# A change to a kernel

A Trainium2 kernel in Tile. Each change is traced through the code before it is run; then its result is given, and at the end why.

## The reference

~~~python
import math
import jax, jax.numpy as jnp
from jax import lax
import numpy as np
D_MODEL = 2048
BATCH = 1
SEQ = 1024
DEPTH = 1
ATT_HEADS = 8
ATT_QK_DIM = 64
ATT_V_DIM = 2 * ATT_QK_DIM
D_ATT = ATT_HEADS * ATT_V_DIM
D_ATT_QK = ATT_HEADS * 2 * ATT_QK_DIM
Q_BLOCK = 128
D_SSM = D_MODEL // 2
SSM_GROUP = 16
SSM_GROUPS = D_SSM // SSM_GROUP
SSM_STATE = 64
DT_MIN = 1e-3
DT_MAX = 1e-1
IN_SIZES = (D_ATT_QK, D_ATT_QK, D_ATT, D_ATT, D_SSM, D_SSM, D_MODEL, D_MODEL)
N_IN = sum(IN_SIZES)
RMS_EPS = 1e-6
kernel_name = "hybrid_diffattn_s5_gated_block"
def rms_norm(x, gain):
    xf = x.astype(jnp.float32)
    y = xf * lax.rsqrt(jnp.mean(xf * xf, axis=-1, keepdims=True) + RMS_EPS)
    return (y * gain.astype(jnp.float32)).astype(x.dtype)
def lambda_init_fn(layer_idx):
    return 0.8 - 0.6 * math.exp(-0.3 * layer_idx)
def diff_attention(q, k, v, lam):
    bsz, seq = q.shape[0], q.shape[1]
    n_blocks = seq // Q_BLOCK
    scale = ATT_QK_DIM ** -0.5
    q_blocks = q.reshape(bsz, n_blocks, Q_BLOCK, ATT_HEADS, 2, ATT_QK_DIM).swapaxes(0, 1)
    k_pos = jnp.arange(seq)
    def one_block(args):
        q_blk, blk = args
        s = jnp.einsum('bqhcd,bkhcd->bhcqk', q_blk, k).astype(jnp.float32) * scale
        q_pos = blk * Q_BLOCK + jnp.arange(Q_BLOCK)
        causal = k_pos[None, :] <= q_pos[:, None]
        s = jnp.where(causal, s, -jnp.inf)
        p = jax.nn.softmax(s, axis=-1)
        w = p[:, :, 0] - lam * p[:, :, 1]
        return jnp.einsum('bhqk,bkhe->bqhe', w.astype(v.dtype), v)
    out = lax.map(one_block, (q_blocks, jnp.arange(n_blocks)))
    return out.swapaxes(0, 1).reshape(bsz, seq, ATT_HEADS, ATT_V_DIM)
def s5_branch(u, lam_re, lam_im, log_dt, b_re, b_im, c_re, c_im, d_skip, w_glu, b_glu):
    f32 = jnp.float32
    bsz, seq, _ = u.shape
    uf = u.astype(f32).reshape(bsz, seq, SSM_GROUPS, SSM_GROUP)
    dt = jnp.exp(log_dt.astype(f32))[:, None]
    lr = lam_re.astype(f32)
    li = lam_im.astype(f32)
    mag = jnp.exp(lr * dt)
    ab_re = mag * jnp.cos(li * dt)
    ab_im = mag * jnp.sin(li * dt)
    nr = ab_re - 1.0
    ni = ab_im
    den = lr * lr + li * li
    coef_re = (nr * lr + ni * li) / den
    coef_im = (ni * lr - nr * li) / den
    br = b_re.astype(f32)
    bi = b_im.astype(f32)
    bb_re = coef_re[..., None] * br - coef_im[..., None] * bi
    bb_im = coef_re[..., None] * bi + coef_im[..., None] * br
    bu_re = jnp.einsum('bsgc,gpc->bsgp', uf, bb_re)
    bu_im = jnp.einsum('bsgc,gpc->bsgp', uf, bb_im)
    a_re = jnp.broadcast_to(ab_re[None, None], (1, seq, SSM_GROUPS, SSM_STATE))
    a_im = jnp.broadcast_to(ab_im[None, None], (1, seq, SSM_GROUPS, SSM_STATE))
    def combine(e1, e2):
        a1r, a1i, b1r, b1i = e1
        a2r, a2i, b2r, b2i = e2
        return (a2r * a1r - a2i * a1i,
                a2r * a1i + a2i * a1r,
                a2r * b1r - a2i * b1i + b2r,
                a2r * b1i + a2i * b1r + b2i)
    _, _, xs_re, xs_im = lax.associative_scan(combine, (a_re, a_im, bu_re, bu_im), axis=1)
    y = (jnp.einsum('bsgp,gcp->bsgc', xs_re, c_re.astype(f32))
         - jnp.einsum('bsgp,gcp->bsgc', xs_im, c_im.astype(f32)))
    y = y.reshape(bsz, seq, D_SSM) + d_skip.astype(f32) * u.astype(f32)
    y = jax.nn.gelu(y.astype(u.dtype))
    return y * jax.nn.sigmoid(y @ w_glu + b_glu)
def setup_inputs(seed: int = 0) -> dict:
    key = jax.random.key(seed)
    ks = jax.random.split(key, 24)
    f32 = jnp.float32
    L = DEPTH
    def nrm(k, shape, std):
        return jax.random.normal(k, shape, f32) * std
    n_idx = jnp.arange(SSM_STATE, dtype=f32)
    lam_re = -0.5 + nrm(ks[10], (L, SSM_GROUPS, SSM_STATE), 0.01)
    lam_im = math.pi * n_idx[None, None, :] + nrm(ks[11], (L, SSM_GROUPS, SSM_STATE), 0.01)
    log_dt = jax.random.uniform(ks[12], (L, SSM_GROUPS), f32,
                                minval=math.log(DT_MIN), maxval=math.log(DT_MAX))
    return {
        "x": jax.random.normal(ks[0], (BATCH, SEQ, D_MODEL), f32),
        "ln_gain": 1.0 + nrm(ks[1], (L, D_MODEL), 0.02),
        "w_in": nrm(ks[2], (L, D_MODEL, N_IN), D_MODEL ** -0.5),
        "q_norm_gain": 1.0 + nrm(ks[3], (L, ATT_QK_DIM), 0.02),
        "k_norm_gain": 1.0 + nrm(ks[4], (L, ATT_QK_DIM), 0.02),
        "lambda_q1": nrm(ks[5], (L, ATT_QK_DIM), 0.1),
        "lambda_k1": nrm(ks[6], (L, ATT_QK_DIM), 0.1),
        "lambda_q2": nrm(ks[7], (L, ATT_QK_DIM), 0.1),
        "lambda_k2": nrm(ks[8], (L, ATT_QK_DIM), 0.1),
        "subln_gain": 1.0 + nrm(ks[9], (L, ATT_V_DIM), 0.02),
        "ssm_lambda_re": lam_re,
        "ssm_lambda_im": lam_im,
        "ssm_log_dt": log_dt,
        "ssm_b_re": nrm(ks[13], (L, SSM_GROUPS, SSM_STATE, SSM_GROUP), (2.0 * SSM_GROUP) ** -0.5),
        "ssm_b_im": nrm(ks[14], (L, SSM_GROUPS, SSM_STATE, SSM_GROUP), (2.0 * SSM_GROUP) ** -0.5),
        "ssm_c_re": nrm(ks[15], (L, SSM_GROUPS, SSM_GROUP, SSM_STATE), (2.0 * SSM_STATE) ** -0.5),
        "ssm_c_im": nrm(ks[16], (L, SSM_GROUPS, SSM_GROUP, SSM_STATE), (2.0 * SSM_STATE) ** -0.5),
        "ssm_d": 1.0 + nrm(ks[17], (L, D_SSM), 0.1),
        "w_glu": nrm(ks[18], (L, D_SSM, D_SSM), D_SSM ** -0.5),
        "b_glu": nrm(ks[19], (L, D_SSM), 0.01),
        "w_proj_att": nrm(ks[20], (L, D_ATT, D_MODEL), D_ATT ** -0.5),
        "w_proj_ssm": nrm(ks[21], (L, D_SSM, D_MODEL), D_SSM ** -0.5),
        "w_out": nrm(ks[22], (L, D_MODEL, D_MODEL), D_MODEL ** -0.5),
    }
def reference(x, ln_gain, w_in, q_norm_gain, k_norm_gain, lambda_q1, lambda_k1, lambda_q2,
              lambda_k2, subln_gain, ssm_lambda_re, ssm_lambda_im, ssm_log_dt, ssm_b_re,
              ssm_b_im, ssm_c_re, ssm_c_im, ssm_d, w_glu, b_glu, w_proj_att, w_proj_ssm, w_out):
    bsz, seq, _ = x.shape
    splits = [int(s) for s in np.cumsum(IN_SIZES)[:-1]]
    for l in range(DEPTH):
        lam_init = lambda_init_fn(l)
        h = rms_norm(x, ln_gain[l])
        proj = h @ w_in[l]
        q, k, v, z_att, u, z_ssm, g_att, g_ssm = jnp.split(proj, splits, axis=-1)
        q = rms_norm(q.reshape(bsz, seq, ATT_HEADS, 2, ATT_QK_DIM), q_norm_gain[l])
        k = rms_norm(k.reshape(bsz, seq, ATT_HEADS, 2, ATT_QK_DIM), k_norm_gain[l])
        v = v.reshape(bsz, seq, ATT_HEADS, ATT_V_DIM)
        lam = (jnp.exp(jnp.sum(lambda_q1[l].astype(jnp.float32) * lambda_k1[l].astype(jnp.float32)))
               - jnp.exp(jnp.sum(lambda_q2[l].astype(jnp.float32) * lambda_k2[l].astype(jnp.float32)))
               + lam_init)
        attn = diff_attention(q, k, v, lam)
        attn = rms_norm(attn, subln_gain[l]) * (1.0 - lam_init)
        y_att = attn.reshape(bsz, seq, D_ATT) * jax.nn.silu(z_att)
        y_ssm = s5_branch(u, ssm_lambda_re[l], ssm_lambda_im[l], ssm_log_dt[l], ssm_b_re[l],
                          ssm_b_im[l], ssm_c_re[l], ssm_c_im[l], ssm_d[l], w_glu[l], b_glu[l])
        y_ssm = y_ssm.astype(x.dtype) * jax.nn.silu(z_ssm)
        merged = (jax.nn.sigmoid(g_att) * (y_att @ w_proj_att[l])
                  + jax.nn.sigmoid(g_ssm) * (y_ssm @ w_proj_ssm[l]))
        x = x + merged @ w_out[l]
    return x
_drawn_inputs = setup_inputs
def setup_inputs(seed=0):
    import zlib
    import numpy as np
    out = dict(_drawn_inputs(seed))
    spreads = {}
    factors = {'ln_gain': 4.846,
     'q_norm_gain': 8.0,
     'k_norm_gain': 8.0,
     'lambda_q1': 200.0,
     'lambda_q2': 3.864,
     'lambda_k2': 5.941,
     'subln_gain': 38.651,
     'ssm_lambda_re': 64.0,
     'ssm_lambda_im': 61.696,
     'ssm_log_dt': 62.12,
     'ssm_b_re': 64.0,
     'ssm_b_im': 64.0,
     'ssm_c_re': 64.0,
     'ssm_c_im': 64.0,
     'ssm_d': 4.386,
     'b_glu': 186.821}
    for name, (base, spread) in spreads.items():
        noise = np.random.default_rng([zlib.crc32(name.encode()), seed]).standard_normal(out[name].shape)
        drawn = base * np.exp(spread * noise) if base else spread * noise
        out[name] = __import__('jax').numpy.asarray(drawn.astype(out[name].dtype))
    for name, factor in factors.items():
        out[name] = (out[name] * factor).astype(out[name].dtype)
    return out
~~~

## The kernel

This version passes the check below. Parts that the changes do not touch are left out, as marked.

~~~python
import itertools
import math
from contextlib import ExitStack
import concourse.bass as bass
import concourse.tile as tile
from concourse import mybir
from concourse._compat import with_exitstack
from concourse.masks import make_identity
F32 = mybir.dt.float32
F32R = mybir.dt.float32r
I32 = mybir.dt.int32
AF = mybir.ActivationFunctionType
ALU = mybir.AluOpType
AX = mybir.AxisListType
PSUM = bass.MemoryType.PSUM
DRAM = bass.MemoryType.DRAM
P = 128
S = 1024
DM = 2048
H = 8
KT = DM // P
NT = S // P
G = 64
CH = 16
NST = 64
TC = 8
NPAIR = G // 2
# ... lines 28 to 34 stand in the diff
LAG_T = 3.1
LAG_V = 4.5
LAG_S = 0.6
EPS = 1e-6
PACE = 27
WARM = 56
LAM_INIT = 0.8 - 0.6 * math.exp(-0.3 * 0)
NEG = -1.0e30
C_LNG = 0
C_GQ = C_LNG + KT
C_GK = C_GQ + 1
C_SUB = C_GK + 1
C_BGLU = C_SUB + 1
C_LRE = C_BGLU + 8
C_LIM = C_LRE + NPAIR
C_LDT = C_LIM + NPAIR
C_D = C_LDT + NPAIR
N_SMALL = C_D + NPAIR
@with_exitstack
def hybrid_block(ctx: ExitStack, tc: tile.TileContext, x_t, x_n, w_t, w_v, w_glu, w_pa, w_ps,
                 w_out, small, lams, ssm_bc, out):
    nc = tc.nc
    V, A, Q, T, D = nc.vector, nc.scalar, nc.gpsimd, nc.tensor, nc.sync
    def after(ins, other):
        tc.add_manual_dep(ins.ins, other.ins.name,
                          mybir.DependencyInfo(mybir.DependencyClass.Sync, mybir.DependencyReason.DATA),
                          reason="order of loads")
    const = ctx.enter_context(tc.tile_pool(name="const", bufs=1))
    dram = ctx.enter_context(tc.tile_pool(name="dram", bufs=1, space=DRAM))
# ... lines 64 to 66 left out
    def split(hi, lo, src, eng=None):
        A.activation(hi, src, AF.Copy)
        (eng or V).tensor_tensor(lo, src, hi.bitcast(F32), ALU.subtract)
    def load_w(src, n, eng=None, pool=None):
        pool, bufs = (wps[0], 2) if pool is None else (pool, 4)
        raw = pool.tile([P, n, WT // n], F32, name="w_raw", tag="w_raw", bufs=bufs)
        D.dma_start(raw, src)
        hi = pool.tile([P, n, WT // n], F32R, name="w_hi", tag="w_hi")
        lo = pool.tile([P, n, WT // n], F32R, name="w_lo", tag="w_lo")
        split(hi, lo, raw, eng)
# ... lines 77 to 167 left out
    sel = const.tile([P, 160], F32R, name="sel")
# ... lines 169 to 185 left out
    d_yg = dram.tile([8, P, S], F32, name="d_yg")
# ... lines 187 to 196 left out
    V.memset(sel.bitcast(F32), 0.0)
    V.memset(sel[0:64, 32:33].bitcast(F32), 1.0)
    V.memset(sel[64:128, 33:34].bitcast(F32), 1.0)
    with tc.tile_pool(name="mk", bufs=1) as mk:
# ... lines 201 to 209 left out
    def act_half(pool, loader):
        ah = [pool.tile([P, 512], F32R, name="ah", tag=f"ah{k}") for k in range(8)]
        al = [pool.tile([P, 512], F32R, name="al", tag=f"al{k}") for k in range(8)]
        for k in range(8):
            loader(k, ah[k], al[k])
        return ah, al
    def run(steps):
        for _ in steps:
            pass
    def proj_steps(src, a, ps, eng=None, pool=None):
        ah, al = a
        for k in range(8):
            if k % 4 == 0:
                wh, wl = load_w(src[:, k:k + 4], 4, eng, pool)
            for n, (w, b) in enumerate(((wh, ah), (wh, al), (wl, ah))):
                yield T.matmul(ps, lhsT=w[:, k % 4], rhs=b[k], start=(k == 0 and n == 0),
# ... lines 226 to 228 left out
    def ps_tile(t, ct, a, psum, blocks):
# ... lines 230 to 232 left out
        D.dma_start(z, d_gs[ct, :, tk])
        ah, al = a
        for k in range(8):
            if k % 4 == 0:
                wh, wl = blocks()
            for n, (w, b) in enumerate(((wh, ah), (wh, al), (wl, ah))):
                T.matmul(ps, lhsT=w[:, k % 4], rhs=b[k], start=(k == 0 and n == 0), stop=(k == 7 and n == 2))
                if k < 7 or n < 2:
                    yield 0
        with tc.high_priority():
            V.tensor_tensor(z, z, ps, ALU.mult)
        D.dma_start(d_ps[ct, :, tk], z)
        yield 1
    def branch_weights():
        def blocks():
            for n in range(2 * KT):
                for b in range(2):
                    yield load_w(w_ps[n % KT, :, 4 * b:4 * b + 4], 4, Q if n < 2 * KT - TAIL else V)
        it = blocks()
        queue = [next(it)]
        def take():
            queue.append(next(it, None))
            return queue.pop(0)
        return take
    def finished(src, t):
        def ld(k, hi, lo):
            for d_, s_ in zip((hi, lo), src):
                D.dma_start(d_.bitcast(F32), s_[k, :, t * 512:(t + 1) * 512])
        return ld
# ... lines 262 to 270 stand in the diff
        sps_ctx = ExitStack()
        sps = sps_ctx.enter_context(tc.tile_pool(name="sps", bufs=1, space=PSUM))
        def pair_steps(src, w):
            blocks = []
            for i in range(4):
                raw = wp.tile([P, 512], F32, name="w_raw", tag="w_raw", bufs=5)
                D.dma_start(raw, src[:, i])
                blocks.append(raw)
            b12, b11, b22, b21 = blocks
            def value(x, y):
                t = wp.tile([P, 512], F32, name="value", tag="value", bufs=2)
                V.tensor_tensor(t, x, y, ALU.add)
                return t
            def parts(i, t):
                hi = wp.tile([P, 512], F32R, name="w_hi", tag=f"w_hi{i}")
                lo = wp.tile([P, 512], F32R, name="w_lo", tag=f"w_lo{i}")
                split(hi, lo, t)
                w[i] = (hi, lo)
            parts(A11, b11)
            yield
            t1 = value(b12, b11)
            t2 = value(t1, b22)
            parts(S2, t2)
            yield
            parts(A12, b21)
            yield
            parts(S1, t1)
            yield
            parts(S3, value(b12, b22))
# ... lines 300 to 305 left out
        def load_pair(src):
            w = {}
            run(pair_steps(src, w))
# ... lines 309 to 313 left out
        def set_steps(rows, a, steps):
            hs, ls = a
            one, two = slice(0, 512), slice(512, 1024)
            def parts(i, j, x, g=None):
# ... lines 318 to 320 left out
                if g is None:
                    split(hi, lo, x)
# ... lines 323 to 351 left out
        def build_set(rows, steps):
            a = new_set()
            run(set_steps(rows, a, steps))
# ... lines 355 to 367 left out
        def plain_pair(n, steps):
            src = w_s(n, 0)
            def weights(i):
                raw = wp.tile([P, 512], F32, name="w_raw", tag="w_raw", bufs=5)
                D.dma_start(raw, src[:, i])
                hi, lo = (wp.tile([P, 512], F32R, name=x, tag=f"{x}{3 + i}") for x in ("w_hi", "w_lo"))
                split(hi, lo, raw)
                return hi, lo
            at = {(0, 1): 0, (0, 0): 1, (1, 1): 2, (1, 0): 3}
            out = {(0, 0): 0, (0, 1): 1, (1, 1): 2, (1, 0): 3}
            w = {}
            ps = {o: acc.tile([P, 512], F32, name="acc", tag="acc") for o in ((0, 0), (1, 0), (0, 1), (1, 1))}
            for k, t in ((0, 0), (0, 1), (1, 0), (1, 1)):
                if t == 0:
                    w[k, 0] = weights(at[k, 0])
                blocks = next(steps)
                for c in range(2):
                    if t == 0 and c == 1:
                        w[k, 1] = weights(at[k, 1])
                    for j in range(4):
                        hi, lo = blocks[k, t, j]
                        wh, wl = (x[:, j * P:(j + 1) * P] for x in w[k, c])
                        for m, (x, y) in enumerate(((wh, hi), (wh, lo), (wl, hi))):
                            T.matmul(ps[c, t], lhsT=x, rhs=y, start=(k == 0 and j == 0 and m == 0),
                                     stop=(k == 1 and j == 3 and m == 2), skip_group_check=True)
                    if k == 1:
                        st = post.tile([P, 512], F32, name="ps", tag="p1", bufs=2)
                        A.activation(st, ps[c, t], AF.Copy)
# ... lines 396 to 402 stand in the diff
                c = slice(j * P, (j + 1) * P)
# ... lines 404 to 410 stand in the diff
        def pair(w, a, out11, out21, out22, out12):
            def bank():
                return acc.tile([P, 512], F32, name="acc", tag="acc")
            pa = bank()
            products(pa, A11, a, w, True)
            p1 = post.tile([P, 512], F32, name="p1", tag="p1", bufs=2)
            A.activation(p1, pa, AF.Copy)
            pb = bank()
            products(pb, S2, a, w, True)
            u2 = post.tile([P, 512], F32, name="u2", tag="u2", bufs=2)
            A.activation(u2, pb, AF.Copy)
            finish()
            products(pa, A12, a, w, False)
            out11(pa)
            pc = bank()
# ... lines 426 to 432 stand in the diff
                products(pb, A22, a, w, False)
                out21(pb, p1)
                products(pc, S4, a, w, False)
                out12(pc, u2)
            pending.append(rest)
        def part(n, a, k, w=None):
            def copied(ps):
                st = post.tile([P, 512], F32, name="ps", tag="u3")
                A.activation(st, ps, AF.Copy)
                D.dma_start(d_p[n, 0], st)
            def done(i, op):
                def f(ps, u):
                    V.tensor_tensor(u, ps, u, op)
                    D.dma_start(d_p[n, i], u)
                return f
            pair(w or load_pair(w_s(n, k)), a, copied, done(1, ALU.add), done(2, ALU.subtract),
                 done(3, ALU.subtract))
        def whole(n, a, k, done, qp, rbc=None, w=None):
            at = ((0, 0), (0, 1), (1, 1), (1, 0))
            qs = {}
            if rbc is None:
                for i in range(4):
                    qs[i] = qp.tile([P, 512], F32, name="q", tag="q")
                    D.dma_start(qs[i], d_p[n, i])
            def other(i):
                if i not in qs:
                    c = i // 2
                    q = qp.tile([P, S], F32, name="q", tag="xr", bufs=8)
# ... lines 461 to 483 left out
        rb_ctx = ExitStack()
        rbc = rb_ctx.enter_context(tc.tile_pool(name="rbp", bufs=1, side="right")).tile([P, S], F32, name="rbc")
        xp = rb_ctx.enter_context(tc.tile_pool(name="xp", bufs=1, side="right"))
        def row(pool=xp):
            return pool.tile([P, S], F32, name="xr", tag="xr", bufs=8)
        warm = sps.tile([P, P], F32, name="warm", tag="v")
        for i in range(WARM):
            T.matmul(warm, lhsT=idr, rhs=idr, start=True, stop=True)
        blocks = []
        steps = plain_blocks([row() for _ in range(8)], gain)
        def keep():
            for b in steps:
                blocks.append(b)
# ... lines 497 to 501 left out
        for t in range(NT):
            for i in range(2):
                xn = row()
# ... lines 505 to 511 left out
        T.transpose(rt, rstd, ident)
# ... lines 513 to 516 left out
        def normed(k):
            x = row()
# ... lines 519 to 529 left out
        run(steps)
# ... lines 531 to 542 left out
        rb_ctx.close()
        ssm_ctx = ExitStack()
        par = ssm_ctx.enter_context(tc.tile_pool(name="par", bufs=1, side="right"))
# ... lines 546 to 553 left out
        def params():
            with tc.tile_pool(name="pro2", bufs=1, side="right") as pro:
# ... lines 556 to 637 left out
        sp = ssm_ctx.enter_context(tc.tile_pool(name="sp", bufs=1, side="right"))
        ssm = {}
        def ssm_step(i):
            ct, q = divmod(i, 4)
            if q == 0:
                ut = sp.tile([P, S], F32, name="ut", tag="b2")
                D.dma_start(ut, d_u[ct])
                unat = sp.tile([P, 8, TC, CH], F32, name="unat", tag="b1")
                utv = ut.rearrange("p (c j) -> p j c", j=TC)
                for b in range(2):
                    tp = sps.tile([P, 4, P], F32, name="tp", tag="tr", bufs=2)
                    for j in range(4):
                        T.transpose(tp[:, j], utv[:, TC - 1 - (4 * b + j)], ident)
# ... lines 651 to 655 left out
            ssm_unit(ct, q, ssm["unat"], ynat)
# ... lines 657 to 659 left out
            for b in range(2):
                tp = sps.tile([P, 4, P], F32, name="tp", tag="tr", bufs=2)
                for j in range(4):
                    T.transpose(tp[:, j], ynat[:, 4 * b + j].rearrange("p g c -> p (g c)"), ident)
                A.activation(yt[:, :, 4 * b:4 * b + 4].rearrange("p c j -> p j c"), tp, AF.Copy)
            D.dma_start(d_yg[ct], yt.rearrange("p c j -> p (c j)"))
        def ssm_unit(ct, q, unat, ynat):
            p0 = ct * 4 + q
            pr = slice(p0, p0 + NP)
            tp = sps.tile([P, 2, P], F32, name="tp", tag="tr", bufs=2)
            for g in range(2):
                T.transpose(tp[:, g], unat[:, 2 * q + g].rearrange("p j c -> p (j c)"), ident)
# ... lines 672 to 703 left out
            for r in range(NP):
                for i in range(2):
                    T.transpose(tp[:, r, :, i], bp[:, i, r].rearrange("p j c -> p (j c)"), ident)
# ... lines 707 to 709 left out
            for r in range(NP):
                for i in range(2):
                    T.matmul(gp[:, r], lhsT=bd[:, r, i], rhs=ca[:, i, r, 0:TC].rearrange("p t c -> p (t c)"),
# ... lines 713 to 725 left out
            for g in range(2):
                T.matmul(vp[:, g // 2, g % 2], lhsT=bm[:, g], rhs=u[:, g], start=True, stop=True)
# ... lines 728 to 766 left out
            for r in range(NP):
                for g2 in range(2):
                    g = 2 * r + g2
                    T.matmul(yp[:, r, g2 * P:(g2 + 1) * P], lhsT=sst[:, g], rhs=cm[:, g],
                             start=True, stop=False, skip_group_check=True)
                    T.matmul(yp[:, r, g2 * P:(g2 + 1) * P], lhsT=u[:, g], rhs=kr[:, g],
                             start=False, stop=True, skip_group_check=True)
            ypf = yp.rearrange("p r n -> p (r n)")
            w1 = sp.tile([P, 256], F32, name="w1", tag="ro", bufs=2)
            A.activation(w1, ypf, AF.Square)
            V.tensor_scalar(w1, w1, 0.044715, 1.0, ALU.mult, ALU.add)
            V.tensor_tensor(w1, w1, ypf, ALU.mult)
            A.activation(w1, w1, AF.Sigmoid, scale=2.0 * math.sqrt(2.0 / math.pi))
            V.tensor_tensor(ynat[:, :, 2 * q:2 * q + 2, :].rearrange("p j g c -> p g j c"),
                            w1.rearrange("p (g j c) -> p g j c", g=2, c=CH),
                            yp.rearrange("p r (g j c) -> p (r g) j c", g=2, c=CH), ALU.mult)
        order = [(kind, n) for kind, i, j in KINDS for n in range(i, j) if kind != "u"]
        units = 0
        for i, (_, n) in enumerate(order):
            part(n, a, 1)
            while units < min(NPAIR, (i + 1) * NPAIR / PACE):
                ssm_step(units)
                units += 1
                if units == NPAIR:
                    ssm_ctx.close()
                    xp_ctx = ExitStack()
                    xp = xp_ctx.enter_context(tc.tile_pool(name="xp2", bufs=1, side="right"))
                    rows = [row(xp) for _ in range(8)]
                    for k in range(8):
                        D.dma_start(rows[k], d_x[k])
                    prepare(rows)
        finish()
        w = {}
        a = build_set(rows, pair_steps(w_s(order[0][1], 0), w))
# ... lines 801 to 807 stand in the diff
        n_norms = [0, 0]
# ... lines 809 to 815 stand in the diff
                yield
                tp = sps.tile([P, 4, 32], F32, name="rqp", tag="tr", bufs=2)
                for j in range(4):
                    T.transpose(tp[:, j], y[:, j * P:(j + 1) * P], ident[0:32, 0:32])
                V.tensor_copy(rq[:, :, 4 * t:4 * t + 4].rearrange("p a t -> p t a"), tp[:, :, 0:16])
            V.tensor_scalar(nrq, rq, -1.0, None, ALU.mult)
# ... lines 822 to 833 stand in the diff
        def split_tiles():
            return (stg.tile([P, 512], F32R, name="sh_", tag="sh_"),
                    stg.tile([P, 512], F32R, name="sl_", tag="sl_", bufs=1))
        def evac_q(h, t, st):
            tk = slice(t * 512, (t + 1) * 512)
            hi, lo = split_tiles()
            A.activation(hi, st, AF.Copy, scale=gqk)
            V.scalar_tensor_tensor(lo, st, gqk, hi.bitcast(F32), ALU.mult, ALU.subtract)
            store2([d[h, :, tk] for d in d_qs], hi, lo)
            norms(st, 2 * h, t)
        def evac_k(h, t, st):
            D.dma_start(d_k[h, :, t * 512:(t + 1) * 512], st)
            norms(st, 16 + 2 * h, t)
        def norms_k():
            def load(n):
                h, t = divmod(n, 2)
                st = stg.tile([P, 512], F32, name="ks", tag="ks", bufs=1)
                D.dma_start(st, d_k[h, :, t * 512:(t + 1) * 512])
                rb = stg.tile([P, 512], F32, name="rb", tag="rb", bufs=1)
                for c in range(2):
                    D.dma_start(rb[64 * c:64 * c + 64],
                                d_rk[2 * h + c:2 * h + c + 1, t * 512:(t + 1) * 512].to_broadcast([64, 512]))
                return st, rb
            ahead = load(0)
            for n in range(16):
                yield
                h, t = divmod(n, 2)
                st, rb = ahead
                V.tensor_tensor(st, st, rb, ALU.mult)
                hi, lo = split_tiles()
                split(hi, lo, st)
                store2([d[h, :, t * 512:(t + 1) * 512] for d in d_ks], hi, lo)
                if n < 15:
                    ahead = load(n + 1)
        def evac_v(h, t, st):
            tp = sps.tile([P, 512], F32, name="vt", tag="tr", bufs=2)
            for j in range(4):
                T.transpose(tp[:, j * P:(j + 1) * P], st[:, j * P:(j + 1) * P], ident)
            hi, lo = split_tiles()
            split(hi, lo, tp)
            store2([d[h, :, t * 512:(t + 1) * 512] for d in d_vs], hi, lo)
        def evac_gate(dst, silu, src=None):
            def f(i, t, st):
                if silu:
                    sg = stg.tile([P, 512], F32, name="sg", tag="sq")
                    A.activation(sg, st, AF.Sigmoid)
                    if src is not None:
                        y = stg.tile([P, 512], F32, name="y", tag="ks", bufs=1)
                        D.dma_start(y, src[i, :, t * 512:(t + 1) * 512])
                        V.tensor_tensor(st, st, y, ALU.mult)
                    Q.tensor_tensor(st, st, sg, ALU.mult)
                else:
                    A.activation(st, st, AF.Sigmoid)
                D.dma_start(dst[i, :, t * 512:(t + 1) * 512], st)
            return f
        evacs = {"q": evac_q, "k": evac_k, "v": evac_v, "za": evac_gate(d_za, True), "zs": evac_gate(d_zs, True, d_yg),
                 "ga": evac_gate(d_ga, False), "gs": evac_gate(d_gs, False)}
        first = {kind: i for kind, i, _ in KINDS}
        for i, (kind, n) in enumerate(order):
# ... lines 893 to 911 stand in the diff
            def load(dst, src):
                ins = D.dma_start(dst.bitcast(F32), src)
                i = next(n)
                if h:
                    after(ins, marks[(h - 1) * NT + 1 + i // 2])
            qs, kh, kl, vs = tiles = [], [], [], []
            for c in range(2):
                rows = slice(64 * c, 64 * c + 64)
                q_, k1, k2 = (kq.tile([P, S], F32R, name=n, tag=f"{n}{c}") for n in ("qs", "kh", "kl"))
                for e in range(2):
                    for x, d_ in ((q_, d_qs[e]), (k1, d_ks[0]), (k2, d_ks[1])):
                        load(x[64 * e:64 * e + 64], d_[h, rows])
                        yield tiles
                qs.append(q_)
                kh.append(k1)
                kl.append(k2)
            for n_, d_ in zip(("vh", "vl"), d_vs):
                vs.append(kq.tile([P, NT, P], F32R, name=n_, tag=n_))
                load(vs[-1], d_[h].rearrange("p (t c) -> p t c", c=P))
                yield tiles
        def load_head(h):
            return list(head_steps(h))[-1]
        wps.append(ctx.enter_context(tc.tile_pool(name="wpool", bufs=3)))
        ev = ctx.enter_context(tc.tile_pool(name="ev", bufs=2))
        kq_ctx = ctx.enter_context(ExitStack())
# ... lines 937 to 965 stand in the diff
                tk = slice(t * 512, (t + 1) * 512)
                if 2 * ct + t > 1:
                    next(head0, None)
                r = gl.tile([P, 512], F32, name="r", tag="r", bufs=3)
                D.dma_start(r, d_zs[ct, :, tk])
                ps = acc.tile([P, 512], F32, name="pg", tag="acc")
                for k in range(8):
                    wh, wl = (x[:, k % 4] for x in ws[k // 4])
                    for n, (x, y) in enumerate(((wh, ya[t][0][k]), (wh, ya[t][1][k]), (wl, ya[t][0][k]))):
                        T.matmul(ps, lhsT=x, rhs=y, start=(k == 0 and n == 0), stop=(k == 7 and n == 2))
                sg = gl.tile([P, 512], F32, name="sg", tag="sg")
                A.activation(sg, ps, AF.Sigmoid, bias=sm[:, C_BGLU + ct:C_BGLU + ct + 1])
                V.tensor_tensor(r, r, sg, ALU.mult)
                hi, lo = (gl.tile([P, 512], F32R, name=n, tag=n) for n in ("yh", "yl"))
                split(hi, lo, r)
                for d_, s_ in zip(d_ys, (hi, lo)):
                    D.dma_start(d_[ct, :, tk], s_.bitcast(F32))
            if ct == 6:
                ps_weights = branch_weights()
        run(head0)
        gl_ctx.close()
    ac2 = ctx.enter_context(tc.tile_pool(name="ac2", bufs=1, space=PSUM, side="right"))
    sums = const.tile([P, H, NT, 2], F32, name="sums")
    ssq = const.tile([P, H, NT], F32, name="ssq")
    with ExitStack() as at:
        at.enter_context(kq_ctx.pop_all())
        wtp = at.enter_context(tc.tile_pool(name="wtp", bufs=1))
        pex = at.enter_context(tc.tile_pool(name="pex", bufs=2))
        osp = at.enter_context(tc.tile_pool(name="osp", bufs=2))
        tiny = at.enter_context(tc.tile_pool(name="tiny", bufs=6))
        ssp = at.enter_context(tc.tile_pool(name="ssp", bufs=2, space=PSUM))
        tps = at.enter_context(tc.tile_pool(name="tps", bufs=1, space=PSUM))
        def weights(i, h, tt, ld):
            qs, kh, kl, _ = ld
# ... lines 1000 to 1008 left out
            for c in range(2):
                for b in range(0, w, 512):
                    n = min(512, w - b)
                    for m, kk in enumerate((kh[c], kl[c])):
                        T.matmul(sc[c][:, b:b + n], lhsT=qs[c][:, tt * P:(tt + 1) * P],
                                 rhs=kk[:, b:b + n], start=(m == 0), stop=(m == 1 and b + n < w),
                                 skip_group_check=True)
                T.matmul(sc[c][:, w - P:w], lhsT=idr, rhs=maskr, start=False, stop=True,
                         skip_group_check=True)
# ... lines 1018 to 1029 left out
        def transpose_w(tt, w, wt):
            t = tt % 4
            for j0 in range(0, tt + 1, 4):
                n = min(4, tt + 1 - j0)
                tp = tps.tile([P, 4, P], F32, name="tp", tag="tp", bufs=2)
                for j in range(n):
                    T.transpose(tp[:, j], w[:, (j0 + j) * P:(j0 + j + 1) * P], ident)
                split(wt[0][:, j0:j0 + n, t * P:(t + 1) * P], wt[1][:, j0:j0 + n, t * P:(t + 1) * P],
                      tp[:, 0:n])
        def values(h, qb, wt, ld):
            nk = 4 * qb + 4
            vh, vl = ld[3]
            wth, wtl = wt
            op = tps.tile([P, 512], F32, name="op", tag="op")
            for j in range(nk):
                q0 = max(0, j - 4 * qb) * P
                for m, (v_, w_) in enumerate(((vh, wth), (vh, wtl), (vl, wth))):
                    T.matmul(op[:, q0:], lhsT=v_[:, j], rhs=w_[:, j, q0:],
                             start=(j == 0 and m == 0), stop=(j == nk - 1 and m == 2),
                             skip_group_check=True)
# ... lines 1050 to 1059 left out
        def sums_of(h, qb, sq):
            sm_ = tps.tile([P, 4, 2], F32, name="osm", tag="op")
            for t in range(4):
                T.matmul(sm_[:, t], lhsT=sq[:, t * P:(t + 1) * P], rhs=ones2, start=True, stop=True)
            V.tensor_copy(ssq[:, h, 4 * qb:4 * qb + 4], sm_[:, :, 0])
        late = []
        def put(i, f):
            late.append((i, f))
            late.sort(key=lambda a: a[0])
        def drain(i):
            while late and late[0][0] <= i:
                late.pop(0)[1]()
        at_step, turn, own = [0.0], [0], [False]
        def filler_bank():
            turn[0] ^= 1
            if ended:
                return bank(ssp, "s")() if turn[0] else bank(ac2)()
            own[0] = bool(turn[0]) and (at_step[0] < NT - 2 or not 0.2 < at_step[0] % NT < 4.3)
            return bank(tps, "op")() if own[0] else bank(ac2)()
        def filler():
            psa0 = act_half(act, finished(d_ys, 0))
            for ct in range(KT):
                yield from ps_tile(0, ct, psa0, filler_bank, ps_weights)
            psa.append(act_half(act, finished(d_ys, 1)))
            for ct in range(KT - TAIL):
                yield from ps_tile(1, ct, psa[0], filler_bank, ps_weights)
# ... lines 1086 to 1088 left out
        def feed(n):
            owed[0] += n
            while owed[0] > 0:
# ... lines 1092 to 1099 left out
        def give_bank():
            while own[0]:
                owed[0] -= 1
                step()
        with tc.manual_schedule(engines={T.engine}):
            for h in range(H):
                ld = heads.get(h) or load_head(h)
                wts = [[wtp.tile([P, 4 * qb + 4, 512], F32R, name=n, tag=f"{n}{qb}") for n in ("wth", "wtl")]
                       for qb in range(2)]
                for n, tt in enumerate(ORDER):
                    i = h * NT + n
                    qb = tt // 4
                    w = weights(i, h, tt, ld)
                    q = FILL[n]
                    put(i + LAG_T, lambda a=(tt, w, wts[qb]): transpose_w(*a))
                    if tt % 4 == 3:
                        def vals(i=i, h=h, qb=qb, wt=wts[qb], ld=ld):
                            give_bank()
                            sq = values(h, qb, wt, ld)
# ... lines 1119 to 1128 left out
            ended.append(1)
            while late:
                feed(6)
                late.pop(0)[1]()
# ... lines 1133 to 1142 left out
        T.transpose(fp, fr.rearrange("p h t -> p (h t)"), ident)
# ... lines 1144 to 1146 left out
    prp = ctx.enter_context(tc.tile_pool(name="prp", bufs=2))
    mg = ctx.enter_context(tc.tile_pool(name="mg", bufs=1))
    po = ctx.enter_context(tc.tile_pool(name="po", bufs=5, space=PSUM))
    ac3 = ctx.enter_context(tc.tile_pool(name="ac3", bufs=2, space=PSUM))
    wp2 = ctx.enter_context(tc.tile_pool(name="wp2", bufs=4))
    def pa_inputs(t, pool):
        tk = slice(t * 512, (t + 1) * 512)
        late = []
        def ld(k, hi, lo):
            r = prp.tile([P, 512], F32, name="pr", tag="pr", bufs=4)
            D.dma_start(r, d_o[k, :, tk])
            f = prp.tile([P, 512], F32, name="pf", tag="pf", bufs=3)
            D.dma_start(f, d_f[k:k + 1, tk].to_broadcast([P, 512]))
            V.tensor_tensor(r, r, f, ALU.mult)
            late.append((hi, lo, r))
            if k:
                split(*late[k - 1])
            if k == 7:
                split(*late[k])
        return act_half(pool, ld)
    halves = [pa_inputs(0, mg)]
    for ct in range(KT - TAIL, KT):
        run(ps_tile(1, ct, psa[0], bank(ac2), ps_weights))
    halves.append(pa_inputs(1, act))
    for t in range(2):
        tk = slice(t * 512, (t + 1) * 512)
        mh, ml = [], []
        for ct in range(KT):
            ps = ac3.tile([P, 512], F32, name="pc", tag="pc")
            mark = list(proj_steps(w_pa[ct], halves[t], ps, None, wp2))[0]
            z = ev.tile([P, 512], F32, name="z", tag="z")
            D.dma_start(z, d_ga[ct, :, tk])
            r = prp.tile([P, 512], F32, name="r", tag="r")
            D.dma_start(r, d_ps[ct, :, tk])
            V.tensor_tensor(z, z, ps, ALU.mult)
            V.tensor_tensor(r, r, z, ALU.add)
            mh.append(mg.tile([P, 512], F32R, name="mh", tag=f"mh{ct}"))
            ml.append(mg.tile([P, 512], F32R, name="ml", tag=f"ml{ct}"))
            split(mh[ct], ml[ct], r)
        for cb in range(4):
            ps = [po.tile([P, 512], F32, name="o", tag="o") for _ in range(4)]
            for k in range(KT):
                wh, wl = load_w(w_out[cb, :, k:k + 1], 1, None, wp2)
                for i in range(4):
                    tt = slice(i * P, (i + 1) * P)
                    for n, (a, w) in enumerate(((mh, wh), (mh, wl), (ml, wh))):
                        T.matmul(ps[i], lhsT=a[k][:, tt], rhs=w[:, 0],
# ... lines 1194 to 1200 left out
def layout(np, inputs):
# ... lines 1202 to 1207 left out
    d["x_t"] = x.T.reshape(KT, P, S).transpose(1, 0, 2)
# ... lines 1209 to 1221 left out
    d["w_glu"] = tiles(f["w_glu"][0])
# ... lines 1223 to 1225 left out
    def pairs(a):
# ... lines 1227 to 1230 left out
    dd = f["ssm_d"][0].reshape(NPAIR, 32).T
    dd = np.concatenate([dd, dd, dd, dd], axis=0)
    d["small"] = np.concatenate([
        f["ln_gain"][0].reshape(KT, P).T, rep(f["q_norm_gain"][0][:, None]),
        rep(f["k_norm_gain"][0][:, None]), f["subln_gain"][0][:, None],
        f["b_glu"][0].reshape(8, P).T, pairs(f["ssm_lambda_re"][0]), pairs(f["ssm_lambda_im"][0]),
        pairs(ldt), dd], axis=1)
    d["lams"] = np.stack([f["lambda_q1"][0], f["lambda_q2"][0], f["lambda_k1"][0], f["lambda_k2"][0]])[None]
    d["ssm_bc"] = np.stack([
        pairs(f["ssm_b_re"][0]), pairs(f["ssm_b_im"][0]),
        pairs(f["ssm_c_re"][0].transpose(0, 2, 1)), pairs(f["ssm_c_im"][0].transpose(0, 2, 1))], axis=2)
    return d
_INS = ["x_t", "x_n", "w_t", "w_v", "w_glu", "w_pa", "w_ps", "w_out", "small", "lams", "ssm_bc"]
def kernel(**inputs):
# ... lines 1245 to 1250 left out
    for name in _INS:
        a = _np.ascontiguousarray(laid[name])
        arrays[f"in_{name}_dram"] = a
        args.append(nc.dram_tensor(f"in_{name}_dram", a.shape, mybir.dt.from_np(a.dtype), kind="ExternalInput").ap())
    args.append(nc.dram_tensor("out_0_dram", (S, DM), F32, kind="ExternalOutput").ap())
# ... lines 1256 to 1259 left out
~~~

## The check

Each version is built for the chip and then run in the instruction-level simulator with its race detector on. The run must end, and the outputs must be finite and agree with the reference within bounds. A version can fail by a data race, a semaphore race, a deadlock, NaN or inf, wrong values, a read of memory that it has not written, or a refusal by the build. The simulator fills memory that was never written with NaN and refuses most reads of bytes that still belong to an earlier tile. Tile gives a tile its slot at its first write; tiles of one tag take their slots in the order in which the code first writes them, while other ready work may be reordered; a deadlock over slots is found when the kernel is built.

## Change 1, to the kernel above

~~~diff
--- before.py
+++ after.py
@@ -28,7 +28,7 @@
 NP = 1
 WT = 512
 TAIL = 3
-FILL = (11, 10, 10, 10, 11, 10, 10, 10)
+FILL = (10, 9, 9, 9, 10, 9, 9, 9)
 KINDS = (("q", 0, 4), ("k", 4, 8), ("v", 8, 12), ("za", 12, 16), ("u", 16, 20), ("zs", 20, 24),
          ("ga", 24, 32), ("gs", 32, 40))
 ORDER = (4, 0, 5, 1, 6, 2, 7, 3)
@@ -262,9 +262,8 @@
     A11, S2, S1, S3, A12, A22, S4 = range(7)
     act = ctx.enter_context(tc.tile_pool(name="act", bufs=1, side="right"))
     with ExitStack() as pa_ctx:
-        wp_ctx = ExitStack()
-        wp = wp_ctx.enter_context(tc.tile_pool(name="wp", bufs=1, side="right"))
-        post = wp_ctx.enter_context(tc.tile_pool(name="post", bufs=1, side="right"))
+        wp = pa_ctx.enter_context(tc.tile_pool(name="wp", bufs=1, side="right"))
+        post = pa_ctx.enter_context(tc.tile_pool(name="post", bufs=1, side="right"))
         hp_ctx = ExitStack()
         hpool = hp_ctx.enter_context(tc.tile_pool(name="hpool", bufs=1))
         acc = pa_ctx.enter_context(tc.tile_pool(name="acc", bufs=4, space=PSUM))
@@ -396,7 +395,11 @@
                         D.dma_start(d_p[n, out[c, t]], st)
         def gain(k):
             return sm[:, C_LNG + k:C_LNG + k + 1]
+        tick, postponed = [0], []
         def products(ps, i, a, w, start):
+            tick[0] += 1
+            while postponed and postponed[0][0] <= tick[0]:
+                postponed.pop(0)[1]()
             hs, ls = a
             wh, wl = w[i]
             for j in range(4):
@@ -404,7 +407,7 @@
                 for n, (x, y) in enumerate(((wh, hs), (wh, ls), (wl, hs))):
                     T.matmul(ps, lhsT=x[:, c], rhs=y[i][j], start=(start and j == 0 and n == 0),
                              stop=(j == 3 and n == 2), skip_group_check=True)
-        pending = []
+        pending, turn, more = [], [0], []
         def finish():
             if pending:
                 pending.pop()()
@@ -426,7 +429,11 @@
             products(pc, S1, a, w, True)
             V.tensor_tensor(pc, pc, p1, ALU.subtract)
             products(pb, S3, a, w, False)
-            u3 = post.tile([P, 512], F32, name="u3", tag="u3")
+            turn[0] ^= 1
+            if more and turn[0]:
+                u3 = more[0].tile([P, 512], F32, name="u3", tag="u3", bufs=1)
+            else:
+                u3 = post.tile([P, 512], F32, name="u3", tag="u3")
             A.activation(u3, pb, AF.Copy)
             out22(pc, u3)
             def rest():
@@ -801,7 +808,8 @@
         xp_ctx.close()
         ev_ctx = ExitStack()
         stg = ev_ctx.enter_context(tc.tile_pool(name="stg", bufs=2, side="right"))
-        qp = ev_ctx.enter_context(tc.tile_pool(name="qp", bufs=8, side="right"))
+        more.append(stg)
+        qp = ev_ctx.enter_context(tc.tile_pool(name="qp", bufs=5, side="right"))
         rq = const.tile([P, 16, NT], F32, name="rq")
         nrq = const.tile([P, 16, NT], F32, name="nrq")
         nps = [sps.tile([P, 512], F32, name=f"nps{t}", tag=("v", "y")[t]) for t in range(2)]
@@ -809,7 +817,7 @@
         def qk_norms():
             for t in range(2):
                 v = stg.tile([32, 512], F32, name="nv", tag="sq")
-                y = stg.tile([32, 512], F32, name="ny", tag="ny", bufs=1)
+                y = stg.tile([32, 512], F32, name="ny", tag="rb", bufs=1)
                 V.tensor_scalar(v, nps[t][0:32], 1.0 / 64, EPS, ALU.mult, ALU.add)
                 newton_rsqrt(stg, y, v, "nr")
                 D.dma_start(d_rk[:, t * 512:(t + 1) * 512], y[16:32])
@@ -822,12 +830,14 @@
         def norms(src, row, t):
             sq = stg.tile([P, 512], F32, name="sq", tag="sq")
             A.activation(sq, src, AF.Square)
-            hi, lo = split_tiles()
+            hi, lo = (stg.tile([P, 512], F32R, name=n, tag=n) for n in ("nh", "nl"))
             split(hi, lo, sq)
-            for n, m in enumerate((hi, lo)):
-                T.matmul(nps[t], lhsT=sel[:, 32 - row:160 - row], rhs=m,
-                         start=(n_norms[t] == 0), stop=(n_norms[t] == 31), skip_group_check=True)
-                n_norms[t] += 1
+            def add():
+                for m in (hi, lo):
+                    T.matmul(nps[t], lhsT=sel[:, 32 - row:160 - row], rhs=m,
+                             start=(n_norms[t] == 0), stop=(n_norms[t] == 31), skip_group_check=True)
+                    n_norms[t] += 1
+            postponed.append((tick[0] + 3, add))
         def store2(dst, hi, lo):
             for d_, s_ in zip(dst, (hi, lo)):
                 D.dma_start(d_, s_.bitcast(F32))
@@ -893,19 +903,37 @@
             f, m = evacs[kind], n - first[kind]
             whole(n, a, 0, lambda c, t, st, f=f, m=m: f(2 * m + c, t, st), qp, None, w)
             w = None
-            if n == 8:
+            if n == 9:
                 steps = qk_norms()
-            if n in (8, 10, 12):
+            if n in (9, 11, 13):
                 next(steps, None)
-            if i == 12:
+            if i == 20:
                 ks = norms_k()
-            if i >= 12:
+            if i >= 20:
                 next(ks, None)
+        def yg_inputs(t, raw):
+            def ld(k, hi, lo):
+                r = raw()
+                D.dma_start(r, d_yg[k, :, t * 512:(t + 1) * 512])
+                split(hi, lo, r)
+            return ld
+        def gate_weights(ct):
+            ws = []
+            for b in range(2):
+                raw = wp.tile([P, 4, P], F32, name="w_raw", tag="w_raw", bufs=5)
+                D.dma_start(raw, w_glu[ct, :, 4 * b:4 * b + 4])
+                m = (2 * ct + b) % 6
+                hi, lo = (wp.tile([P, 4, P], F32R, name=n, tag=f"{n}{m}") for n in ("w_hi", "w_lo"))
+                split(hi, lo, raw)
+                ws.append((hi, lo))
+            return ws
+        ahead = gate_weights(0)
+        ya = act_half(act, yg_inputs(0, lambda: wp.tile([P, 512], F32, name="ya", tag="value", bufs=2)))
         finish()
+        run(ks)
         ev_ctx.close()
         hp_ctx.close()
         sps_ctx.close()
-        wp_ctx.close()
         marks = {}
         def head_steps(h):
             n = itertools.count()
@@ -937,29 +965,17 @@
         kq = kq_ctx.enter_context(tc.tile_pool(name="kq", bufs=2))
         gl_ctx = ExitStack()
         gl = gl_ctx.enter_context(tc.tile_pool(name="gl", bufs=2))
-        gw = gl_ctx.enter_context(tc.tile_pool(name="gw", bufs=1, side="right"))
         heads = {}
         def first_head():
             for heads[0] in head_steps(0):
                 yield
         head0 = first_head()
-        def yg_inputs(t):
-            def ld(k, hi, lo):
-                r = gl.tile([P, 512], F32, name="ya", tag="ya", bufs=4)
-                D.dma_start(r, d_yg[k, :, t * 512:(t + 1) * 512])
-                split(hi, lo, r)
-            return ld
-        def gate_weights(ct):
-            ws = []
-            for b in range(2):
-                raw = gw.tile([P, 4, P], F32, name="w_raw", tag="w_raw", bufs=3)
-                D.dma_start(raw, w_glu[ct, :, 4 * b:4 * b + 4])
-                hi, lo = (gw.tile([P, 4, P], F32R, name=n, tag=n, bufs=4) for n in ("w_hi", "w_lo"))
-                split(hi, lo, raw)
-                ws.append((hi, lo))
-            return ws
-        ahead = gate_weights(0)
-        ya = [act_half(act, yg_inputs(0)), act_half(gw, yg_inputs(1))]
+        pairs = [kq.tile([P, 2, 512], F32R, name="y2", tag=x) for x in
+                 ("qs0", "kh0", "kl0", "qs1", "kh1", "kl1", "vh", "vl")]
+        ya = [ya, ([x[:, 0] for x in pairs], [x[:, 1] for x in pairs])]
+        load = yg_inputs(1, lambda: gl.tile([P, 512], F32, name="ya", tag="ya", bufs=4))
+        for k in range(8):
+            load(k, ya[1][0][k], ya[1][1][k])
         for ct in range(8):
             ws, ahead = ahead, gate_weights(ct + 1) if ct < 7 else None
             for t in range(2):
~~~

### Trace

1. Hunks in order.
 - `FILL`: each entry one lower, 82 to 74 filler steps a head.
 - `wp`, `post` move to `pa_ctx`; the `wp_ctx.close()` goes.
 - `products` gains `tick` and `postponed`.
 - `turn`, `more` are new; `u3` alternates between `post` and `stg`.
 - `qp` bufs 8 to 5.
 - `ny` moves to tag `rb`.
 - `norms`: new tags `nh`, `nl` (2 bufs), matmuls on `nps[t]` postponed by three ticks.
 - `qk_norms` starts at n=9, `norms_k` at i=20, with `run(ks)` at the end.
 - Gate weights move to `wp` tags `w_hi0..5`/`w_lo0..5`; first activation half loads before `finish()`; second half lies in eight `kq` tiles.

2. `FILL`. `ps_tile` yields 23 zeros and a one, 24 steps. The filler holds 16 + 13 tiles, 696 steps. Old supply 8 x 82 = 656, new 592, plus `feed(6)` per late entry. Does an unfinished filler leave `d_ps` unwritten and `psa` short? `psa.append` comes after 16 tiles, 384 steps, well inside 592. The rest depends on a drain in lines 1133 to 1142, which are left out. The printed lines neither prove nor refute it, so this stays a residual risk.

3. Does the slower filler hold the `op` bank when `values` needs it? A tile takes about 24/9 = 2.7 steps instead of 2.4. `vals` falls at n=6 and 7 plus 4.5, that is 2.5 and 3.5 mod 8. After the first six steps, `own` can become true only outside 0.2 to 4.3. A tile started at 0.2 could last to 2.9, past 2.5, but `vals` calls `give_bank()`, whose `while own[0]` steps the tile to its end first. A `sums_of` at lag 0.6 would fall at 3.1 and 4.1, inside the barred interval. The longer tile is covered.

4. Postponed norms: do all 32 matmuls per `nps[t]` come before the read? Number one pair's ticks: A11=1, S2=2, then `finish()` runs the previous rest (A22=3, S4=4), A12=5, S1=6, S3=7. The last K pair, n=7, leaves its rest for pair n=8. Its norms come after ticks 3 and 4, so their adds run at ticks 6 and 7 of that pair. Even a norm made after tick 7 would run at tick 10, the A22 of pair n=9, before `if n == 9`. Rows: 16 norms per t, two matmuls each, give 32; `start` at 0 and `stop` at 31 are evaluated inside `add`, in traced order. Entries have rising ticks, so popping the head suffices. The accumulation is complete before the reader.

5. The slots of `nh`. Norms occur after ticks 3, 4, 5 and 7; for the first three of these, the first add is traced at tick 6. The third `nh` therefore asks for a slot while the first tile's matmul is not yet traced. Is this a cycle? The first matmul reads the first `nh`, `nl`, `sel` and its own bank, none of which depends on the third norm. PE is not manually scheduled here: `manual_schedule` opens only for attention. The third activation is held back until the slot is free, and other ready work proceeds. A stall can occur, with no cycle.

6. `qp` at 5. `whole` traces four `q` loads at once while the previous pair still owes two in `rest`. That is six wanted and five slots. The last load waits for the previous pair's `out21`/`out12`, which are traced in this pair's `finish()` and do not need the new tile. New `q` tiles beyond the fifth slot wait only on older outputs. The body of `whole` is partly left out; the shown part yields no loop.

7. `u3` in `stg`, one buffer. Its printed reader is `out22(pc, u3)`, called at once; `rest` uses `p1` and `u2`. `more` is empty until `stg` exists. `turn` is rebound later in the same function, but after the last `pair` call, so the filler's own `turn` does no harm.

8. `ny` with tag `rb`. The `ny` of t=0 is made at n=9 and transposed at n=11, after which t=1's is made; that is transposed at n=13. The first `rb` appears at i=20. The single slot is passed on in traced order.

9. `norms_k`. `order` has 36 entries, so i=20..35 gives 16 nexts: the first reaches the first yield, leaving fifteen blocks processed by i=35. `run(ks)` does the sixteenth before `ev_ctx.close()`. Tag `ks` is shared with the gate's `y` for zs, n=20..23, i=16..19. The pending zs outputs are finished inside `whole` at i=20, before that iteration's `next(ks)`. `d_rk` is complete at n=11. All K blocks are therefore stored before the heads read them.

10. Gate weights in `wp`. Tiles `[P,4,P]` and `[P,512]` are both 2 KiB. `gate_weights(0)` takes m=0 and 1, the old A11 and S2, both already consumed by the last pair; the pending rest uses A22=5 and S4=6. m=5 comes first at ct=2, long after `finish()`. Live sets: ct and ct+1 need four of six numbers, so an early release is not needed.

11. First half in `act` before `finish()`. `d_yg` is complete since the SSM units. If `new_set` shares those tags (left out), the writes wait on the last pair's reads of them, which do not depend on the new tiles. The raws use `value`, two buffers, read by `split` at once.

12. Second half in `kq`. Eight tags, each `[P,2,512]`, 4 KiB, equal to `[P,S]` and `[P,NT,P]`. `pairs` is written before the first `next(head0)`, so it takes one of two slots and head 0 the other. Head 1 takes the first slot after the last gate matmul at ct=7. Halves `x[:,0]` and `x[:,1]` are each fully written by `load` for k=0..7. Every read has a writer; `pairs` in `layout` is another function's name.

13. Space, gate phase. Removed `gw`: 6 + 16 KiB weights and 32 KiB activations, 54 KiB. Kept `wp`: raws 10, `value` 4, seven hi/lo pairs 28; `post` 10: 52 KiB in visible tags. Not a growth. In the evac phase `nh`, `nl`, `u3` add 10 KiB, `ny` and three `q` give back 8, so 2 KiB more; that total cannot be formed because `hpool`'s contents are left out.

14. Pool order. On the right `ev_ctx` closes above `post` and `wp`; `pa_ctx` later unwinds `acc`, `post`, `wp`. Left pools open after `hp_ctx.close()`. PSUM takes no new tile.

15. Weighing: no certain fault is found. The riskiest new access is the third `nh` waiting on a matmul traced later; the independent `add` matmul, free to be scheduled first, closes it. What remains is the unseen filler drain and a 2 KiB growth of unknown margin. The forecast is a pass.

Verdict before the run: it passes the check (chance of passing: 77 in 100).

### Result

The version passed the check. It also gave the right result on a Trainium2 chip.

## Why change 1 passed

A near version produced NaN or inf:

~~~text
NonfiniteError: d_k0_75 has 32768 nan elements, 50%
~~~

From that version to this one (the hunks that bear on the fault; 4 others are left out):

~~~diff
--- before.py
+++ after.py
@@ -913,9 +912,27 @@
             if i >= 20:
                 next(ks, None)
+        def yg_inputs(t, raw):
+            def ld(k, hi, lo):
+                r = raw()
+                D.dma_start(r, d_yg[k, :, t * 512:(t + 1) * 512])
+                split(hi, lo, r)
+            return ld
+        def gate_weights(ct):
+            ws = []
+            for b in range(2):
+                raw = wp.tile([P, 4, P], F32, name="w_raw", tag="w_raw", bufs=5)
+                D.dma_start(raw, w_glu[ct, :, 4 * b:4 * b + 4])
+                m = (2 * ct + b) % 6
+                hi, lo = (wp.tile([P, 4, P], F32R, name=n, tag=f"{n}{m}") for n in ("w_hi", "w_lo"))
+                split(hi, lo, raw)
+                ws.append((hi, lo))
+            return ws
+        ahead = gate_weights(0)
+        ya = act_half(act, yg_inputs(0, lambda: wp.tile([P, 512], F32, name="ya", tag="value", bufs=2)))
         finish()
+        run(ks)
         ev_ctx.close()
         hp_ctx.close()
         sps_ctx.close()
-        wp_ctx.close()
         marks = {}
         def head_steps(h):
~~~

The tightest place is the end of `norms_k`. The generator does `yield` before it works on each `n`, so a `next` that starts it does no block. `order` has 36 entries, so starting at `if i == 20:` gives calls for i=20 to 35, sixteen in all, and these finish blocks 0 to 14. Block 15, `h, t = divmod(15, 2)` = (7, 1), is stored only by the added `run(ks)`, before `ev_ctx.close()`. The earlier kernel began at `if i == 12:`, with 24 calls, so the generator ran to its end there.

The near version has the late start already but not `run(ks)`. Columns 512 to 1023 of head 7 in `d_ks` then stay unwritten, and the simulator's memory fill is NaN. `load(x[64 * e:64 * e + 64], d_[h, rows])` reads 64 x 1024 = 65536 elements; half is 64 x 512 = 32768, exactly the message's `32768 nan elements, 50%`. That `d_k0_75` is the tensor behind `d_ks[0]` is likely, since its declaration is left out.

The deciding rule comes from the code: a generator that yields first needs one call more than it has blocks, or a drain. The NaN fill is the checker's stated behaviour.

The trace in hindsight. The forecast was right. Step 9 decided it: it counted sixteen calls, fifteen finished blocks, and gave the sixteenth to `run(ks)`, although step 15 named the third `nh` as the riskiest access instead. 

The pass settles, for the build and the simulated run, the doubts on the `nh` slots, the five `q` slots, the 2 KiB growth in the evac phase and the rest of the filler. Step 2 left open whether a drain stands in left-out lines; step 3's lags and step 6's `whole` body also rest partly on lines not printed, and step 11 left `new_set` open.

To carry over. When a change delays the start of a generator that is advanced once per loop trip and yields before each block, count the remaining calls against blocks plus one, and look for a drain before the stored blocks are read.
